# A change to a kernel

A Trainium2 kernel in raw Bass. Each change is traced through the code before it is run; then its result is given, and at the end why.

## The inputs

From the reference program:

~~~python
D_MODEL = 1024
BATCH = 1
SEQ = 512
DEPTH = 1
HEAD_DIM = 64
A_HEADS = D_MODEL // 128
B_HEADS = D_MODEL // 256
C_HEADS = D_MODEL // 256
A_DIM = A_HEADS * HEAD_DIM
B_DIM = B_HEADS * HEAD_DIM
C_DIM = C_HEADS * HEAD_DIM
D_MIX = A_DIM + B_DIM + C_DIM
IN_SPLITS = (A_DIM, A_DIM, A_DIM, A_HEADS, 2 * B_DIM, B_DIM, B_HEADS, B_HEADS, B_DIM, C_DIM, C_DIM, C_DIM, C_DIM)
IN_WIDTH = 3 * A_DIM + A_HEADS + 4 * B_DIM + 2 * B_HEADS + 4 * C_DIM
Q_BLOCK = 128
MLSTM_CHUNK = 64
HGRN_CHUNK = 16
MLSTM_CONV = 4
FFN_CONV = 3
D_FF = ((8 * D_MODEL // 3 + 255) // 256) * 256
EPS = 1e-6
ROPE_THETA = 10000.0
NORM_EPS = 1e-6
DIFF_HEADS = 4
DIFF_HEAD_DIM = 64
DIFF_V_DIM = 2 * DIFF_HEAD_DIM
DIFF_WIDTH = DIFF_HEADS * DIFF_V_DIM
DIFF_QK_COLS = DIFF_HEADS * 2 * DIFF_HEAD_DIM
MLA_HEADS = 4
MLA_NOPE = 128
MLA_ROPE = 64
MLA_V = 128
MLA_Q_RANK = 384
MLA_KV_RANK = 256
MLA_WIDTH = MLA_HEADS * MLA_V
IN_COLS = sum(SPLIT_SIZES)
_drawn_inputs = setup_inputs
def setup_inputs(seed=0):
    out = dict(first_inputs(seed))
    for name, value in second_inputs(seed + 1).items():
        if name != "x":
            out[name + "_2"] = value
    return out
def setup_inputs(seed=0):
    import zlib
    import numpy as np
    out = dict(_drawn_inputs(seed))
    spreads = {}
    factors = {'a_q_g': 5.184,
     'a_k_g': 5.099,
     'out_g': 4.174,
     'norm_ffn_g': 4.647,
     'ffn_conv_b': 4.396,
     'norm_in_2': 3.403,
     'diff_lambda_q1_2': 43.584,
     'diff_lambda_q2_2': 8.0,
     'diff_lambda_k2_2': 8.0,
     'diff_subln_2': 22.538,
     'mla_q_norm_2': 8.0,
     'mla_kv_norm_2': 8.0,
     'diff_lambda_k1_2': 8.0}
    for name, (base, spread) in spreads.items():
        noise = np.random.default_rng([zlib.crc32(name.encode()), seed]).standard_normal(out[name].shape)
        drawn = base * np.exp(spread * noise) if base else spread * noise
        out[name] = __import__('jax').numpy.asarray(drawn.astype(out[name].dtype))
    for name, factor in factors.items():
        out[name] = (out[name] * factor).astype(out[name].dtype)
    return out
~~~

## The kernel

This version passes the check below. Parts that the changes do not touch are left out, as marked.

~~~python
from contextlib import ExitStack
import numpy as np
import concourse.bass as bass
from concourse import mybir
F32 = mybir.dt.float32
F32R = mybir.dt.float32r
BF16 = mybir.dt.bfloat16
I32 = mybir.dt.int32
ACT = mybir.ActivationFunctionType
ALU = mybir.AluOpType
AX = mybir.AxisListType
P = 128
T = 512
NB = T // P
D = 1024
KD = D // P
HD = 64
AH, BH, CH = 8, 4, 4
LC = 16
NC = T // LC
DFF = 2816
FT = DFF // P
FHALF = (12, FT - 12)
# ... lines 24 to 29 left out
FIRST = 3
KIB = 1024
OFF_AQ, OFF_AK, OFF_AV, OFF_AF, OFF_BQK, OFF_BV, OFF_BI, OFF_BF, OFF_BO, OFF_CQ, OFF_CF, OFF_CI, OFF_CG, _ = (
    int(v) for v in np.cumsum([0, 512, 512, 512, 8, 512, 256, 4, 4, 256, 256, 256, 256, 256]))
OFF_DQ, OFF_DK, OFF_DV, OFF_DG, OFF_CQ2, OFF_CKV, OFF_KR, OFF_MG, OFF_GD, OFF_GM, _ = (
    int(v) for v in np.cumsum([0, 512, 512, 512, 512, 384, 256, 64, 512, 1024, 1024]))
# ... lines 36 to 46 left out
NCC = sum(n for _, n in CCOL.values())
# ... lines 48 to 51 left out
        at, n = CCOL[name]
# ... lines 53 to 70 left out
def two_blocks(nc, x_d, w_in_d, b_in_d, w_gate_d, w_out_d, w_up_d, w_down_d, pos_d, w_in2_d, lam_d, w_uq_d, w_ukv_d,
               w_pd_d, w_pm_d, w_out2_d, g_mix_d, g_fin_d, par_d, con_d, out_d):
    ctx = ExitStack()
    with ctx:
        base = 1152
        def sb(name, shape, dt, kib):
            return nc.alloc_sbuf_tensor_at(name, shape, dt, offset=base + int(round(kib * KIB)))
# ... lines 78 to 82 left out
        act_step, dve_step = (sem(n) for n in ("act_step", "dve_step"))
# ... lines 84 to 87 left out
        gate_ln, gate_m, gate_rows, gate_cols, gate_cols_out, negC_ready = (
            sem(n) for n in ("gate_ln", "gate_m", "gate_rows", "gate_cols", "gate_cols_out", "negC_ready"))
        hg_a, hg_a_used, hg_q, hg_att_s, hg_kdT_mm, hg_kdT_s = (
            sem(n) for n in ("hg_a", "hg_a_used", "hg_q", "hg_att_s", "hg_kdT_mm", "hg_kdT_s"))
        hg_vx, hg_u_mm, hg_u_s, hg_scan, hg_rep_mm, hg_dm, hg_in_mm, hg_o_mm, hg_n, hg_done = (
            sem(n) for n in ("hg_vx", "hg_u_mm", "hg_u_s", "hg_scan", "hg_rep_mm", "hg_dm", "hg_in_mm", "hg_o_mm", "hg_n", "hg_done"))
        nrm_sq, nrm_mm, nrm_rs, nrm_done, qk_done = (sem(n) for n in ("nrm_sq", "nrm_mm", "nrm_rs", "nrm_done", "qk_done"))
        conv_b, qkB_ready, ml_m_mm, ml_w, ml_e, ml_s_mm, ml_p, ml_o_mm, ml_o_s = (
# ... lines 96 to 99 left out
        ya_sq, ya_var, ya_rs, ya_n, ya_hi, ys_hi, y_lo = (sem(n) for n in ("ya_sq", "ya_var", "ya_rs", "ya_n", "ya_hi", "ys_hi", "y_lo"))
        n_sq, n_acc, n_mm, n_rs, col_mm, n_hi, n_lo = (sem(n) for n in ("n_sq", "n_acc", "n_mm", "n_rs", "col_mm", "n_hi", "n_lo"))
# ... lines 102 to 109 left out
        lat_sq, lat_rs, lat_t, lat_hi, lat_lo = (sem(n) for n in ("lat_sq", "lat_rs", "lat_t", "lat_hi", "lat_lo"))
# ... lines 111 to 124 left out
        con = sb("con", [P, NCC], F32, 96)
# ... lines 126 to 130 left out
        M = 104
        xtok = sb("xtok", [P, NB, D], F32, M + 28)
        htok = sb("htok", [P, NB, D], F32, M + 44)
# ... lines 134 to 142 stand in the diff
        qT = sb("qT", [P, 4, T], F32, M + 28)
        kT = sb("kT", [P, 4, T], F32, M + 36)
# ... lines 145 to 147 left out
        bv = sb("bv", [P, NB, BH, HD + 1], F32, M + 68.25)
        bo = sb("bo", [P, 2, T], F32, M + 72.5)
        cq = sb("cq", [P, 2, NC, LC + 1], F32, M + 76.5)
# ... lines 151 to 157 left out
        g2 = sb("g2", [96, T], F32, M + 104.75)
# ... lines 159 to 165 left out
        PM = [sb(f"PM{i}", [P, 1280], F32, M + 5 * i) for i in range(2)]
# ... lines 167 to 227 left out
        bank = [ctx.enter_context(nc.psum_tensor(f"bank{i}", [P, T], F32)) for i in range(6)]
        def cc(name, r=slice(0, P)):
            at, n = CCOL[name]
            return con[r, at:at + n]
# ... lines 232 to 245 left out
        colB = sm(32)
# ... lines 247 to 262 left out
        def chunk(name, *areas):
            parts, at = [], 0
# ... lines 265 to 274 left out
        tile_at = {}
        last_use = {}
        def tile(name, of=None):
            tile_at[name] = len(tiles)
            tiles.append(name)
            if of is not None:
                last_use[chunk_of[of]] = len(tiles) - 1
# ... lines 282 to 291 left out
        order = []
        def stage(*s):
            order.append(s)
# ... lines 295 to 302 left out
        def in_chunk(name, at):
            chunk(name, k_in[:, :, at:at + 256])
        for i in range(2):
# ... lines 306 to 315 stand in the diff
            for i in range(2):
                in_chunk(f"{kind}{i}", at + 256 * i)
        def in_tile(kind, i, of):
            if (kind, i) in tile_at:
                last_use[chunk_of[of]] = tile_at[kind, i]
# ... lines 321 to 417 stand in the diff
            chunk(f"wo_a{half}", k_out[:, 0:4, 512 * half:512 * half + 512])
        fox = [(qb, h) for qb in range(NB) for h in range(AH)]
        def attention(name, heads, norm, fill_at):
            n = NB * heads
            for u in range(n + 8):
# ... lines 423 to 441 left out
                for f in fill_at.get(u, []):
                    if f[0] in no_tile:
                        stage(*f)
                    elif len(f) == 3 and isinstance(f[2], int):
                        begin(*f)
                    elif len(f) == 3:
                        in_tile(*f)
# ... lines 449 to 464 stand in the diff
            stage("n_sq", 0, j)
            if j < KD // 2:
                stage("n_split", 0, j)
        stage("n_last", 0)
        for j in range(KD // 2, KD):
            stage("n_split", 0, j)
# ... lines 471 to 479 stand in the diff
            k0, nk = half * FHALF[0], FHALF[half]
            for j in range(KD):
                chunk(f"down{half}{j}", k_down[:, k0:k0 + nk, P * j:P * j + P])
# ... lines 483 to 499 left out
        for kind, at in (("dq", OFF_DQ), ("dk", OFF_DK), ("dv", OFF_DV)):
# ... lines 501 to 549 left out
        planned, order = order, []
        due = {last_use[c - FIRST]: c for c in range(FIRST, len(chunks))}
# ... lines 552 to 560 stand in the diff
        assert not due and not late
        landed = []
        for c, (name, parts, n) in enumerate(chunks):
            landed.append((landed[c - 2] if c >= 2 else 0) + 16 * sum(len(sources) for _, _, _, sources in parts))
# ... lines 565 to 575 left out
        def at_ring(name):
            return ring[tile_at[name] % 2]
        def v3(ap, b):
            return ap.rearrange("p (a b) -> p a b", b=b)
        def nslot(i, j):
            return (j + KD // 2) % KD if i == 0 else j
# ... lines 582 to 588 stand in the diff
        block = ctx.enter_context(nc.Block())
        @block.sync
        def _(sp):
            x_b = x_d.rearrange("(b p) d -> p b d", p=P)
            for b in range(NB):
                sp.dma_start(xtok[:, b, :], x_b[:, b, :]).then_inc(x_in[b], 16)
                if b == 0:
                    sp.dma_start(con[:, 0:P + 1], con_d[:, 0:P + 1]).then_inc(con_in, 16)
# ... lines 597 to 625 left out
        def _(pool):
# ... lines 627 to 637 left out
        def _(pe):
# ... lines 639 to 651 left out
            def open_bank(name):
                n = tile_at[name]
                if n >= 2:
                    pe.wait_ge(ring_free[n % 2], n // 2)
                return ring[n % 2]
            def channels(name, of, col, acts, nk=KD, part=0, before=None, turn=0, begun=0, until=None):
                out = at_ring(name) if begun else open_bank(name)
                wh, wl = weights(of, part)
                ah, al = acts
                pairs = [((wh[:, k, col:col + P], wl[:, k, col:col + P]), (ah[:, (k + turn) % KD, :], al[:, (k + turn) % KD, :]))
                         for k in range(begun, until or nk)]
                mm = product(out[:], pairs, before=before, first=(begun == 0), last=until is None)
                if until is None:
                    mm.then_inc(tile_done, 1)
            def tokens(name, of, i, acts, begun=0, until=2):
                out = at_ring(name) if begun else open_bank(name)
                wh, wl = weights(of)
                ah, al = acts
                for s in range(begun, until):
                    b = 2 * i + s
                    pairs = [((ah[:, k, b * P:b * P + P], al[:, k, b * P:b * P + P]), (wh[:, k, :], wl[:, k, :])) for k in range(KD)]
                    mm = product(out[:, 256 * s:256 * s + 256], pairs)
                if until == 2:
                    mm.then_inc(tile_done, 1)
# ... lines 676 to 681 left out
            for s in order:
# ... lines 683 to 696 left out
                elif kind in ("c_f", "c_q", "c_g", "b_o", "gates"):
                    def split(k):
# ... lines 699 to 721 stand in the diff
                    first = 0 if n == 0 else j
# ... lines 723 to 729 stand in the diff
                    pe.wait_ge(hg_q, 1)
# ... lines 731 to 733 left out
                elif kind == "hg_rep":
# ... lines 735 to 745 stand in the diff
                elif kind == "hg_u":
# ... lines 747 to 749 left out
                    pe.wait_ge(hg_vx, n + 1)
                    if n >= 2:
                        pe.wait_ge(hg_u_s, n - 1)
                    for hh in range(2):
                        mm = pe.matmul(bank[4 + n % 2][64 * hh:64 * hh + 64, :], kdT[:, p, b, 64 * hh:64 * hh + 64],
                                       Vx[2 * (n % 2) + hh][:], start=True, stop=True)
                    mm.then_inc(hg_u_mm, 1)
                elif kind == "hg_in":
                    p = s[1]
# ... lines 759 to 765 stand in the diff
                            mm = pe.matmul(bank[hh][r, b * P:b * P + P], ci[:, b, (2 * p + hh) * HD:(2 * p + hh + 1) * HD],
                                           Dm[hh][:, b, :], start=(b == 0), stop=False)
                    mm.then_inc(hg_in_mm, 1)
                elif kind == "hg_o":
                    p, b = s[1:]
                    pe.wait_ge(hg_scan, p + 1)
# ... lines 772 to 805 stand in the diff
                    h = s[1]
                    pe.wait_ge(ml_p, 4 * h + 4)
                    if h >= 1:
# ... lines 809 to 815 stand in the diff
                elif kind == "yb":
                    p = s[1]
                    out = open_bank(("yb", p))
# ... lines 819 to 852 left out
                elif kind == "fox_v":
# ... lines 854 to 858 left out
                    if qb % 2 == 0 and h % 4 == 0:
                        of = ("a_v", 2 * (h // 4) + qb // 2)
# ... lines 861 to 868 left out
                elif kind == "ya":
                    qb = s[1]
                    out = open_bank(("ya", qb))
                    pe.wait_ge(ya_n, qb + 1)
# ... lines 873 to 892 stand in the diff
                elif kind == "wo_b":
# ... lines 894 to 904 left out
                elif kind == "n_sum":
# ... lines 906 to 909 left out
                    pe.matmul(bank[0][:], cc("ones"), sacc[:], start=True, stop=True).then_inc(n_mm, 1)
                elif kind == "rs_col":
                    pe.wait_ge(n_rs, 2)
                    for b in range(NB):
                        mm = pe.matmul(bank[5][:, b:b + 1], rsn[:, b * P:b * P + P], con[:, 0:1], start=True, stop=True)
# ... lines 915 to 922 stand in the diff
                    def first(k):
                        pe.wait_ge(hid_lo, k0 + k + 1)
                    out = open_bank(s)
                    wh, wl = weights(f"down{half}{j}")
                    product(out[:], [((wh[:, k, :], wl[:, k, :]), (hidH[:, (k0 + k) % HSLOT, :], hidL[:, (k0 + k) % HSLOT, :]))
                                     for k in range(nk)], before=first if j == 0 else None).then_inc(tile_done, 1)
                elif kind in ("dq", "dk", "dg", "mg", "gd", "gm"):
                    def first(k):
                        pe.wait_ge(n_lo, KD + k + 1)
# ... lines 932 to 946 left out
                elif kind in ("qn", "qr", "kn"):
# ... lines 948 to 960 left out
                    first = 3 if kind == "kn" else 0
                    product(out[:], [(w, (latH[first + k][:], latL[first + k][:])) for k, w in enumerate(st)]).then_inc(tile_done, 1)
                elif kind == "mv":
# ... lines 964 to 966 left out
                    of = [w.rearrange("p k (h n) -> p k h n", h=4) for w in (wh, wl)]
# ... lines 968 to 1054 left out
                    def first(k):
                        pe.wait_ge(m_lo, k + 1)
# ... lines 1057 to 1066 left out
        def _(act):
# ... lines 1068 to 1073 left out
            def A(out, src, func, **more):
                home = {ACT.Exp: "natural_log_exp_and_others", ACT.Ln: "natural_log_exp_and_others", ACT.Silu: "silu_and_others",
                        ACT.Sin: "silu_and_others", ACT.Sigmoid: "sigmoid_and_others"}.get(func)
                if home is not None and home != loaded[0]:
                    loaded[0] = home
                    act.preload_act_table_set(home)
                return act.activation(out, src, func, **more)
            for s in order:
# ... lines 1082 to 1111 left out
                elif kind == "c_q":
                    p = s[1]
                    act.wait_ge(tile_done, upto(s))
                    A(cq[:, p, :, 0:LC], v3(at_ring(s)[:], LC), ACT.Silu, bias=pc("b_cq", p)).then_inc(bank_free(s), 1)
                elif kind == "c_g":
                    act.wait_ge(tile_done, upto(s))
                    A(cg[:, s[1], :], at_ring(s)[:], ACT.Silu, bias=pc("b_cg", s[1])).then_inc(bank_free(s), 1)
                elif kind == "b_o":
                    act.wait_ge(tile_done, upto(s))
                    A(bo[:, s[1], :], at_ring(s)[:], ACT.Sigmoid, bias=pc("b_bo", s[1])).then_inc(bank_free(s), 1)
# ... lines 1122 to 1128 stand in the diff
                    A(g1[:], g1[:], ACT.Exp, scale=-1.0).then_inc(act_step, 1)
                    act.wait_ge(act_step, step())
                    A(g1[:], g1[:], ACT.Ln, bias=1.0).then_inc(gate_ln, 1)
                elif kind == "gate_exp":
                    act.wait_ge(gate_m, 1)
                    A(g3[32:36, :], g3[32:36, :], ACT.Exp, scale=-1.0).then_inc(gate_rows, 1)
# ... lines 1135 to 1139 left out
                elif kind == "hg_att_out":
                    act.wait_ge(hg_a_used, LC)
                    act.wait_ge(hg_q, 1)
                    A(attS[:], bank[0][:], ACT.Identity).then_inc(hg_att_s, 1)
                elif kind == "hg_kdT":
                    p = s[1]
                    act.wait_ge(hg_kdT_mm, p + 1)
                    A(kdT[:, p].rearrange("p b d -> p (b d)"), bank[4 + p][:], ACT.Identity).then_inc(hg_kdT_s, 1)
                elif kind == "hg_u":
# ... lines 1149 to 1157 stand in the diff
                    if n >= 2:
                        act.wait_ge(nrm_done, n - 1)
                    if kind == "hg_sq":
                        act.wait_ge(hg_o_mm, i + 1)
                        for hh in range(2):
# ... lines 1163 to 1165 left out
                    else:
                        src = (qT if i < 4 else kT)[:, i % 4, :]
                        of = ("a_q" if i < 4 else "a_k", i % 4)
                        act.wait_ge(bank_free(of), drains(of))
                        A(scr[n % 2][:], src, ACT.Square).then_inc(nrm_sq, 1)
                elif kind in ("hg_y", "qk_norm"):
                    n = s[1] + (2 if kind == "qk_norm" else 0)
                    act.wait_ge(nrm_mm, n + 1)
                    A(scr[n % 2][:], nrm_bank(n)[:], ACT.Ln, bias=cc("eps"), scale=1.0 / HD).then_inc(act_step, 1)
                    act.wait_ge(act_step, step())
                    A(scr[n % 2][:], scr[n % 2][:], ACT.Exp, scale=-0.5).then_inc(nrm_rs, 1)
# ... lines 1177 to 1186 stand in the diff
                    act.wait_ge(act_step, step())
                    A(rsB, msB, ACT.Exp, scale=-0.5).then_inc(yb_rs, 1)
# ... lines 1189 to 1211 left out
                elif kind == "y_split":
                    i = s[1]
                    src = (bo if i < 2 else cg)[:, i % 2, :]
# ... lines 1215 to 1218 left out
                        act.wait_ge(tile_done, upto(("a_v", 3)))
# ... lines 1220 to 1224 left out
                elif kind == "n_sq":
                    i, j = s[1:]
                    src = ("wo_a", j) if i == 0 else ("down", 1, j)
                    act.wait_ge(bank_free(src), drains(src))
                    before = (KD - 1) * i + max(j - 2, 0)
# ... lines 1230 to 1391 left out
        def _(dve):
# ... lines 1393 to 1396 left out
            TT, TS, STT, CP = dve.tensor_tensor, dve.tensor_scalar, dve.scalar_tensor_tensor, dve.tensor_copy
# ... lines 1398 to 1402 left out
            for s in order:
# ... lines 1404 to 1498 left out
                elif kind == "decay":
# ... lines 1500 to 1503 left out
                    for part in range(3):
                        CP(negT[:], negC[:]).then_inc(dve_step, 1)
                        dve.wait_ge(dve_step, step())
                        CP(negB[32 * part:32 * part + 8, :], negT[:]).then_inc(negC_ready, 1)
                        dve.wait_ge(negC_ready, part + 1)
                        if part < 2:
                            TT(negC[:], negC[:], negT[:], ALU.subtract).then_inc(dve_step, 1)
# ... lines 1511 to 1528 stand in the diff
                    dve.wait_ge(hg_a, n + 1)
                    m = LC + 1 - j
                    ins = TT(q64[:, :, j:LC + 1], q64[:, :, j:LC + 1], f64[:, :, j:j + 1].broadcast_to([P, 64, m]), ALU.mult)
# ... lines 1532 to 1540 left out
                elif kind == "hg_rep":
                    p, hh = s[1:]
# ... lines 1543 to 1547 left out
                elif kind == "hg_vx":
# ... lines 1549 to 1552 left out
                    of = ("c_i", b // 2)
# ... lines 1554 to 1560 left out
                    ins.then_inc(hg_vx, 1)
                elif kind == "hg_scan":
                    p = s[1]
                    CP(Gx[:], cq[:, p, :, LC:LC + 1].rearrange("p c o -> p o c").broadcast_to([P, HD // 2, NC])).then_inc(dve_step, 1)
                    dve.wait_ge(dve_step, step())
# ... lines 1566 to 1572 stand in the diff
                            dve.wait_ge(dve_step, step())
                    ins.then_inc(hg_scan, 1)
                    dve.wait_ge(hg_scan, p + 1)
                elif kind == "hg_y":
                    p = s[1]
                    dve.wait_ge(nrm_rs, p + 1)
# ... lines 1579 to 1585 left out
                elif kind == "conv":
# ... lines 1587 to 1590 left out
                    dve.wait_ge(bank_free(("b_qk", t)), drains(("b_qk", t)))
                    TS(qkB[:, t, :], bqk[:, t, 0:T], pc("w_bconv", t), None, ALU.mult).then_inc(dve_step, 1)
                    dve.wait_ge(dve_step, step())
                    for k in range(1, 4):
                        ins = STT(qkB[:, t, :], bqk[:, t, k:k + T], pc("w_bconv", 4 * k + t), qkB[:, t, :], ALU.mult, ALU.add)
                        if k < 3:
# ... lines 1597 to 1620 stand in the diff
                    dve.wait_ge(ml_o_mm, h + 1)
                    CP(Oh[:].rearrange("p b e -> p (b e)"), bank[3][:, 0:260]).then_inc(ml_o_s, 1)
                    dve.wait_ge(ml_o_s, h + 1)
                    den = Oh[:, :, HD:HD + 1].rearrange("p b o -> p (b o)")
# ... lines 1625 to 1684 left out
                elif kind == "ya":
# ... lines 1686 to 1689 left out
                    TT(yt[:], v3(at_ring(s)[:], P), wide(pc("g_out", 0, 4), P), ALU.mult).then_inc(bank_free(s), 1)
                elif kind == "ya_l":
                    qb = s[1]
                    dve.wait_ge(ya_hi, qb + 1)
# ... lines 1694 to 1700 stand in the diff
                elif kind == "wo_a":
                    j = s[1]
                    dve.wait_ge(tile_done, upto(s))
                    dve.wait_ge(bank_free(("wo_b", j)), drains(("wo_b", j)))
                    TT(xT[:, j, :], xT[:, j, :], at_ring(s)[:], ALU.add).then_inc(bank_free(s), 1)
# ... lines 1706 to 1712 left out
                elif kind == "n_split":
                    i, j = s[1:]
                    src = ("wo_a", j) if i == 0 else ("down", 1, j)
# ... lines 1716 to 1978 left out
        at, n = PCOL[name]
# ... lines 1980 to 1983 left out
    for name, at, n in (("b_aq", OFF_AQ, 512), ("b_ak", OFF_AK, 512), ("b_bqk", OFF_BQK, 512), ("b_bo", OFF_BO, 256),
                        ("b_cq", OFF_CQ, 256), ("b_cf", OFF_CF, 256), ("b_cg", OFF_CG, 256)):
# ... lines 1986 to 1996 left out
    for row, at, n in ((0, OFF_AF, AH), (32, OFF_BI, BH), (64, OFF_BF, BH)):
# ... lines 1998 to 2015 left out
~~~

## The check

Each version is built for the chip and then run in the instruction-level simulator with its race detector on. The run must end, and the outputs must be finite and agree with the reference within bounds. A version can fail by a data race, a semaphore race, a deadlock, NaN or inf, wrong values, a read of memory that it has not written, or a refusal by the build. The simulator fills memory that was never written with NaN and refuses most reads of bytes that still belong to an earlier tile.

## Change 1, to the kernel above

~~~diff
--- before.py
+++ after.py
@@ -134,9 +134,9 @@
         zeros = sb("zeros", [P, T], BF16, M + 113.75)
         sqx = sb("sqx", [P, NB, D], F32, M + 12)
         gmix = sb("gmix", [P, D], F32, M)
-        U = sb("U", [P, HD, NC], F32, M)
+        U = [sb(f"U{i}", [P, HD, NC], F32, M + 44 * i) for i in range(2)]
         Gx = sb("Gx", [P, HD // 2, NC], F32, M + 8)
-        Ab = [sb(f"Ab{i}", [P, 2, T], F32, M + 12 + 4 * i) for i in range(2)]
+        Ab = [sb(f"Ab{i}", [P, 2, T], F32, M + (12, 16, 28, 32)[i]) for i in range(4)]
         Vx = [sb(f"Vx{i}", [P, 8, HD], F32, M + 12 + 2 * i) for i in range(4)]
         kd = sb("kd", [P, 2, NC, LC], F32, M + 20)
         kdT = sb("kdT", [P, 2, NB, P], F32, M + 24)
@@ -306,10 +306,10 @@
             chunk(f"c_f{i}", k_in[:, :, OFF_CF + P * i:OFF_CF + P * i + P])
         in_chunk("c_q", OFF_CQ)
         chunk("gates", w_gate_d)
+        in_chunk("c_i", OFF_CI)
         for i in range(2):
             in_chunk(f"b_qk{i}", OFF_BQK + 256 * i)
         in_chunk("c_g", OFF_CG)
-        in_chunk("c_i", OFF_CI)
         in_chunk("b_o", OFF_BO)
         in_chunk("b_v", OFF_BV)
         for kind, at in (("a_q", OFF_AQ), ("a_k", OFF_AK), ("a_v", OFF_AV)):
@@ -321,97 +321,121 @@
             else:
                 tile((kind, i), of)
             stage(kind, i)
-        def begin(kind, i, part):
-            if part == 0:
+        begun = {}
+        def begin(kind, i, until):
+            if (kind, i) not in begun:
                 tile((kind, i))
-            stage("begin", kind, i, part)
+            stage("begin", kind, i, begun.get((kind, i), 0), until)
+            begun[kind, i] = until
         att = iter(range(LC - 1, -1, -1))
+        def each(kind, *parts):
+            for p, b in parts:
+                stage(kind, p, b)
+        def first_half(kind, i, of):
+            begin(kind, i, 1 if kind in ("c_i", "b_v", "a_v") else KD // 2)
+        def two_halves(kind, i, of, between=(), after=()):
+            first_half(kind, i, of)
+            for s in between:
+                stage(*s)
+            in_tile(kind, i, of)
+            for s in after:
+                stage(*s)
+        def products(n):
+            for _ in range(n):
+                stage("hg_att", next(att))
         in_tile("c_f", 0, "c_f0")
         in_tile("c_f", 1, "c_f1")
         in_tile("c_q", 0, "c_q")
         in_tile("c_q", 1, "c_q")
         stage("hg_begin")
-        def attend(n):
-            for _ in range(n):
-                stage("hg_att", next(att))
+        products(2)
         in_tile("gates", 0, "gates")
-        attend(2)
-        in_tile("b_qk", 0, "b_qk0")
-        attend(3)
-        in_tile("b_qk", 1, "b_qk0")
-        attend(3)
-        in_tile("b_qk", 2, "b_qk1")
-        attend(3)
-        in_tile("b_qk", 3, "b_qk1")
-        attend(3)
-        in_tile("c_g", 0, "c_g")
-        attend(2)
-        in_tile("c_g", 1, "c_g")
+        products(1)
+        stage("gate_ln")
+        windows = iter(range(LC - 1, -1, -1))
+        for kind, i, of in (("c_i", 0, "c_i"), ("c_i", 1, "c_i"), ("b_qk", 0, "b_qk0"), ("b_qk", 1, "b_qk0"),
+                            ("b_qk", 2, "b_qk1"), ("b_qk", 3, "b_qk1"), ("c_g", 0, "c_g"), ("c_g", 1, "c_g")):
+            first_half(kind, i, of)
+            stage("hg_win", next(windows))
+            if (kind, i) < ("c_g", 0) or kind == "c_i" or (kind, i) == ("c_g", 0):
+                products(1)
+            in_tile(kind, i, of)
+            stage("hg_win", next(windows))
+            if kind != "c_g":
+                products(1)
+            if (kind, i) == ("b_qk", 3):
+                stage("conv", 0)
+            if (kind, i) == ("c_g", 0):
+                stage("conv", 1)
+        stage("hg_att_out")
+        first_half("b_o", 0, "b_o")
+        each("hg_kdT", (0, 0), (1, 0))
+        each("hg_vx", (0, 0), (0, 1))
+        in_tile("b_o", 0, "b_o")
+        stage("conv", 2)
+        first_half("b_o", 1, "b_o")
+        each("hg_u", (0, 0), (0, 1))
+        each("hg_vx", (0, 2), (0, 3))
+        each("hg_rep", (0, 0), (0, 1))
+        in_tile("b_o", 1, "b_o")
+        each("hg_u", (0, 2), (0, 3))
+        each("hg_vx", (1, 0), (1, 1))
+        stage("hg_scan", 0)
+        stage("conv", 3)
+        stage("conv_act")
+        first_half("b_v", 0, "b_v")
+        stage("hg_in", 0)
+        in_tile("b_v", 0, "b_v")
+        each("hg_o", (0, 0), (0, 1))
+        each("hg_u", (1, 0), (1, 1))
+        each("hg_vx", (1, 2), (1, 3))
+        first_half("b_v", 1, "b_v")
+        each("hg_o", (0, 2), (0, 3))
+        stage("hg_sq", 0)
+        in_tile("b_v", 1, "b_v")
+        each("hg_u", (1, 2), (1, 3))
+        stage("hg_scan", 1)
+        each("hg_rep", (1, 0), (1, 1))
+        first_half("a_q", 0, "a_q0")
+        stage("hg_y", 0)
+        in_tile("a_q", 0, "a_q0")
         stage("gate_math")
-        stage("hg_att_out")
-        stage("hg_kdT", 0)
-        stage("hg_kdT", 1)
-        in_tile("c_i", 0, "c_i")
+        first_half("a_q", 1, "a_q0")
+        stage("hg_in", 1)
+        each("hg_o", (1, 0))
         stage("gate_exp")
-        def each(kind, p, parts):
-            for i in parts:
-                stage(kind, p, i)
-        each("hg_vx", 0, (0, 1))
-        in_tile("c_i", 1, "c_i")
-        each("hg_u", 0, (0, 1))
-        each("hg_vx", 0, (2, 3))
-        in_tile("b_o", 0, "b_o")
+        in_tile("a_q", 1, "a_q0")
+        each("hg_o", (1, 1))
+        first_half("a_q", 2, "a_q1")
+        each("hg_o", (1, 2), (1, 3))
+        stage("hg_sq", 1)
+        in_tile("a_q", 2, "a_q1")
         stage("gate_cols")
-        each("hg_u", 0, (2, 3))
-        each("hg_rep", 0, (0, 1))
-        stage("hg_scan", 0)
-        stage("conv", 0)
-        in_tile("b_o", 1, "b_o")
-        each("hg_vx", 1, (0, 1))
-        stage("hg_in", 0)
-        each("hg_o", 0, (0, 1))
-        begin("b_v", 0, 0)
-        each("hg_o", 0, (2, 3))
-        stage("hg_sq", 0)
-        stage("conv", 1)
-        in_tile("b_v", 0, "b_v")
-        stage("hg_y", 0)
-        each("hg_u", 1, (0, 1))
-        each("hg_vx", 1, (2, 3))
-        stage("conv", 2)
-        in_tile("b_v", 1, "b_v")
-        each("hg_u", 1, (2, 3))
-        each("hg_rep", 1, (0, 1))
-        stage("hg_scan", 1)
-        stage("conv", 3)
-        stage("decay")
-        in_tile("a_q", 0, "a_q0")
-        stage("conv_act")
-        for part in range(3):
-            begin("a_q", 1, part)
-            if part == 0:
-                stage("hg_in", 1)
-            each("hg_o", 1, ((0,), (1,), (2, 3))[part])
-        stage("hg_sq", 1)
-        in_tile("a_q", 1, "a_q0")
         stage("hg_y", 1)
         stage("qk_sq", 0)
-        rest = [("a_q", 2, "a_q1"), ("a_q", 3, "a_q1")] + [("a_k", i, f"a_k{i // 2}") for i in range(4)]
-        rest += [("a_v", i, f"a_v{i // 2}") for i in (0, 2)]
-        for i, (kind, t, of) in enumerate(rest):
-            in_tile(kind, t, of)
+        def norm(i):
             stage("qk_norm", i)
             if i + 1 < 8:
                 stage("qk_sq", i + 1)
-            if 1 <= i <= BH:
-                stage("ml_o", i - 1)
-            if i < BH:
-                stage("ml", i)
-            if i == BH + 1:
-                stage("yb_norm")
-            if i >= BH + 2:
-                tile(("yb", i - BH - 2))
-                stage("yb", i - BH - 2)
+        for h, (kind, i, of) in enumerate([("a_q", 3, "a_q1")] + [("a_k", i, f"a_k{i // 2}") for i in range(4)]):
+            first_half(kind, i, of)
+            if h < BH:
+                stage("ml_m", h)
+            in_tile(kind, i, of)
+            if h >= 1:
+                stage("ml_o", h - 1)
+            if h < BH:
+                stage("ml_s", h)
+                norm(h)
+        stage("decay")
+        norm(4)
+        first_half("a_v", 0, "a_v0")
+        norm(5)
+        stage("yb_norm")
+        in_tile("a_v", 0, "a_v0")
+        norm(6)
+        first_half("a_v", 2, "a_v1")
+        norm(7)
         for half in range(2):
             chunk(f"wo_b{half}", k_out[:, 4:8, 512 * half:512 * half + 512])
         for half in range(2):
@@ -449,16 +473,17 @@
                     else:
                         tile(f)
                         stage(*f)
-        no_tile = ("y_split", "gate_act", "lat_t")
+        no_tile = ("y_split", "y_low", "gate_act", "lat_t")
         def wo_b(*js):
             return [("wo_b", j, f"wo_b{j // 4}") for j in js]
         attention("fox", AH, "ya", {
-            1: [("a_v", 1, 0)], 2: [("a_v", 1, "a_v0")], 3: [("a_v", 3, 0)], 4: [("a_v", 3, "a_v1"), ("y_split", 0)],
-            5: [("y_split", 1)], 6: [("wo_b", 0, 0), ("y_split", 2)], 7: [("y_split", 3)], 8: [("wo_b", 0, 1)], 9: wo_b(0),
-            10: [("wo_b", 1, 0)], 11: [("wo_b", 1, 1)], 13: wo_b(1), 14: [("wo_b", 2, 0)], 15: [("wo_b", 2, 1)], 16: wo_b(2),
-            17: [("wo_b", 3, 0)], 18: [("wo_b", 3, 1)], 19: wo_b(3), 22: [("wo_b", 4, 0)], 23: [("wo_b", 4, 1)], 24: wo_b(4),
-            34: [("wo_b", 5, 0), ("wo_b", 5, 1)], 36: wo_b(5) + [("wo_b", 6, 0), ("wo_b", 6, 1)], 37: wo_b(6),
-            38: [("wo_b", 7, 0), ("wo_b", 7, 1)] + wo_b(7)})
+            1: [("a_v", 2, "a_v1"), ("yb", 0), ("yb", 1), ("a_v", 1, 1)], 2: [("a_v", 1, "a_v0")], 3: [("a_v", 3, 1)],
+            4: [("y_split", 0), ("a_v", 3, "a_v1")], 5: [("y_low", 0), ("y_split", 1)], 6: [("y_low", 1), ("y_split", 2)],
+            7: [("y_low", 2), ("y_split", 3), ("wo_b", 0, 2)], 8: [("y_low", 3)], 9: [("wo_b", 0, 4)] + wo_b(0),
+            10: [("wo_b", 1, 2)], 11: [("wo_b", 1, 4)], 13: wo_b(1), 14: [("wo_b", 2, 2)], 15: [("wo_b", 2, 4)], 16: wo_b(2),
+            17: [("wo_b", 3, 2)], 18: [("wo_b", 3, 4)], 19: wo_b(3), 22: [("wo_b", 4, 2)], 23: [("wo_b", 4, 4)], 24: wo_b(4),
+            34: [("wo_b", 5, 2), ("wo_b", 5, 4)], 36: wo_b(5) + [("wo_b", 6, 2), ("wo_b", 6, 4)], 37: wo_b(6),
+            38: [("wo_b", 7, 2), ("wo_b", 7, 4)] + wo_b(7)})
         for j in range(KD):
             tile(("wo_a", j), f"wo_a{j // 4}")
             stage("wo_a", j)
@@ -471,9 +496,11 @@
         def up_pair(c):
             for kind, at in (("gate", 0), ("up", DFF)):
                 chunk(f"{kind}{c}", k_up[:, :, at + 256 * c:at + 256 * c + 256])
+                if (kind, c) == ("gate", 0):
+                    for i in range(2):
+                        begin(kind, i, KD // 2)
                 for i in (2 * c, 2 * c + 1):
-                    tile((kind, i), f"{kind}{c}")
-                    stage(kind, i)
+                    in_tile(kind, i, f"{kind}{c}")
                     if (kind, i) == ("gate", 0):
                         stage("n_sum", 0)
         def down_half(half):
@@ -552,9 +579,11 @@
         late = []
         for s in planned:
             order.append(s)
-            order += late
-            late = []
-            if s[0] != "begin" and s in tile_at and tile_at[s] in due:
+            drained = s[0] != "begin" and s in tile_at
+            if drained:
+                order += late
+                late = []
+            if drained and tile_at[s] in due:
                 c = due.pop(tile_at[s])
                 order.append(("w_hi", c))
                 late.append(("w_lo", c))
@@ -582,7 +611,8 @@
         def x_bank(b, half):
             return (ring + bank)[2 * b + half]
         def nrm_bank(n):
-            return bank[4 if n >= 1 else 2]
+            return bank[4]
+        SEG = (0, 512, 896, 1152)
         def score(b):
             return (bank[1][:, 0:T], bank[2][:, 0:T - P], bank[5][:, 0:T - 2 * P], bank[2][:, T - P:T])[b]
         HG = {("u", p, b): p * NB + b for p in range(2) for b in range(NB)}
@@ -699,23 +729,24 @@
                         if k % (KD // 2) == 0:
                             pe.wait_ge(h_lo, 2 * NB - 1 + k // (KD // 2))
                     if kind == "c_f":
-                        channels(s, f"c_f{s[1]}", 0, act, before=split if s[1] == 0 else None)
+                        channels(s, f"c_f{s[1]}", 0, act, before=split if s[1] == 0 else None, begun=begun.get(s, 0))
                     else:
-                        channels(s, kind, P * s[1], act)
+                        channels(s, kind, P * s[1], act, begun=begun.get(s, 0))
                 elif kind in ("b_qk", "a_q", "a_k"):
-                    channels((kind, s[1]), f"{kind}{s[1] // 2}", P * (s[1] % 2), act, begun=6 if s == ("a_q", 1) else 0)
+                    channels(s, f"{kind}{s[1] // 2}", P * (s[1] % 2), act, begun=begun.get(s, 0))
                 elif kind in ("c_i", "b_v"):
-                    tokens((kind, s[1]), kind, s[1], act, begun=1 if s == ("b_v", 0) else 0)
+                    tokens(s, kind, s[1], act, begun=begun.get(s, 0))
                 elif kind == "a_v":
-                    tokens((kind, s[1]), f"a_v{s[1] // 2}", s[1] % 2, act, begun=s[1] % 2)
+                    tokens(s, f"a_v{s[1] // 2}", s[1] % 2, act, begun=begun.get(s, 0))
                 elif kind == "gate_cols":
                     pe.wait_ge(gate_rows, 2)
+                    pe.wait_ge(hg_dm, 4)
                     for n, src in enumerate((g1, g3)):
                         for b in range(NB):
-                            mm = pe.transpose(bank[2][:, 16 * n + 4 * b:16 * n + 4 * b + 4], src[32:36, b * P:b * P + P],
+                            mm = pe.transpose(bank[3][:, 16 * n + 4 * b:16 * n + 4 * b + 4], src[32:36, b * P:b * P + P],
                                               con[32:36, 32:36])
                     mm.then_inc(gate_cols, 1)
-                elif kind == "hg_att":
+                elif kind == "hg_win":
                     j = s[1]
                     n = LC - 1 - j
                     pe.wait_ge(hg_a, n + 1)
@@ -723,7 +754,7 @@
                     row = CCOL["win"][0] + LC - 1 - j
                     for p in range(2):
                         mm = pe.matmul(v3(bank[0][64 * p:64 * p + 64, :], LC)[:, :, first:], con[:, row:row + 64],
-                                       v3(Ab[n % 2][:, p, :], LC)[:, :, first:], start=(n == 0), stop=(n == LC - 1))
+                                       v3(Ab[n % 4][:, p, :], LC)[:, :, first:], start=(n == 0), stop=(n == LC - 1))
                     mm.then_inc(hg_a_used, 1)
                 elif kind == "hg_kdT":
                     p = s[1]
@@ -735,11 +766,8 @@
                     p, hh = s[1:]
                     n = 2 * p + hh
                     pe.wait_ge(hg_att_s, 1)
-                    if n == 0:
-                        pe.wait_ge(gate_cols_out, 1)
                     if n >= 2:
                         pe.wait_ge(hg_dm, n - 1)
-                        pe.wait_ge(nrm_rs, 1)
                     at = slice(32 * n, 32 * n + LC)
                     pe.matmul(bank[2 + hh][:], cc("rep", at), attS[at, :],
                               start=True, stop=True).then_inc(hg_rep_mm, 1)
@@ -759,7 +787,6 @@
                     pe.wait_ge(hg_dm, 2 * p + 2)
                     if p == 1:
                         pe.wait_ge(hg_n, 2)
-                        pe.wait_ge(nrm_rs, 1)
                     for b in range(NB):
                         for hh in range(2):
                             r = slice(64 * hh, 64 * hh + 64)
@@ -772,34 +799,37 @@
                     for c in range(max(8 * b, 1), 8 * b + 8):
                         for hh in range(2):
                             r = slice(64 * hh, 64 * hh + 64)
-                            mm = pe.matmul(bank[hh][r, c * LC:c * LC + LC], U[r, :, c - 1], cq[r, p, c, 0:LC],
+                            mm = pe.matmul(bank[hh][r, c * LC:c * LC + LC], U[p][r, :, c - 1], cq[r, p, c, 0:LC],
                                            start=False, stop=(c == NC - 1))
                     if b == NB - 1:
                         mm.then_inc(hg_o_mm, 1)
                 elif kind in ("hg_y", "qk_norm"):
                     n = s[1] + (2 if kind == "qk_norm" else 0)
                     pe.wait_ge(nrm_sq, n + 1)
-                    if n == 1:
+                    if n == 0:
                         pe.wait_ge(hg_u_s, 2 * NB)
-                    if n >= 2:
+                    else:
                         pe.wait_ge(nrm_rs, n)
                     pe.matmul(nrm_bank(n)[:], cc("blk"), scr[n % 2][:], start=True, stop=True).then_inc(nrm_mm, 1)
-                elif kind == "ml":
+                elif kind == "ml_m":
+                    h = s[1]
+                    if h == 0:
+                        pe.wait_ge(hg_done, 2)
+                        pe.wait_ge(gate_rows, 2)
+                    else:
+                        pe.wait_ge(ml_w, 4 * h)
+                    pe.matmul(bank[0][:], con[32:36, 32 + h:33 + h].broadcast_to([4, P]), g2[32:36, :],
+                              start=True, stop=True).then_inc(ml_m_mm, 1)
+                elif kind == "ml_s":
                     h = s[1]
                     r = slice(64 * (h % 2), 64 * (h % 2) + 64)
                     if h == 0:
-                        pe.wait_ge(hg_done, 2)
                         pe.wait_ge(hg_dm, 4)
                         pe.wait_ge(hg_u_s, 2 * NB)
                         pe.wait_ge(qkB_ready, 1)
-                        pe.wait_ge(gate_rows, 2)
-                    if h >= 1:
-                        pe.wait_ge(ml_w, 4 * h)
-                    pe.matmul(bank[0][:], con[32:36, 32 + h:33 + h].broadcast_to([4, P]), g2[32:36, :],
-                              start=True, stop=True).then_inc(ml_m_mm, 1)
+                    else:
+                        pe.wait_ge(ml_p, 4 * h)
                     for b in range(NB):
-                        if h >= 1:
-                            pe.wait_ge(ml_p, 4 * h)
                         pe.matmul(score(b), qkB[r, 2 + h // 2, b * P:b * P + P], qkB[r, h // 2, b * P:T],
                                   start=True, stop=True).then_inc(ml_s_mm, 1)
                 elif kind == "ml_o":
@@ -809,7 +839,7 @@
                         pe.wait_ge(ml_o_s, h)
                     for tb in range(NB):
                         for b in range(tb + 1):
-                            at = (0, 512, 896, 1152)[b] + (tb - b) * P
+                            at = SEG[b] + (tb - b) * P
                             mm = pe.matmul(bank[3][:, 65 * tb:65 * tb + 65], PM[h % 2][:, at:at + P], bv[:, b, h, :],
                                            start=(b == 0), stop=(b == tb))
                     mm.then_inc(ml_o_mm, 1)
@@ -873,20 +903,25 @@
                     for j in range(4):
                         mm = pe.transpose(out[:, j * P:j * P + P], on[:, 2 * j:2 * j + 2, :], ident)
                     mm.then_inc(tile_done, 1)
-                elif kind == "begin" and s[1] == "a_v":
-                    tokens(s[1:3], f"a_v{s[2] // 2}", s[2] % 2, act, until=1)
-                elif kind == "begin" and s[1] == "b_v":
-                    tokens(s[1:3], "b_v", s[2], act, until=1)
-                elif kind == "begin" and s[1] == "a_q":
-                    channels(s[1:3], f"a_q{s[2] // 2}", P * (s[2] % 2), act, begun=2 * s[3], until=2 * s[3] + 2)
+                elif kind == "begin" and s[1] in ("a_v", "b_v", "c_i"):
+                    of = f"a_v{s[2] // 2}" if s[1] == "a_v" else s[1]
+                    tokens(s[1:3], of, s[2] % 2, act, begun=s[3], until=s[4])
+                elif kind == "begin" and s[1] in ("b_qk", "a_q", "a_k"):
+                    channels(s[1:3], f"{s[1]}{s[2] // 2}", P * (s[2] % 2), act, begun=s[3], until=s[4])
+                elif kind == "begin" and s[1] in ("c_f", "c_q", "c_g", "b_o", "gates"):
+                    channels(s[1:3], f"c_f{s[2]}" if s[1] == "c_f" else s[1], 0 if s[1] == "c_f" else P * s[2], act, begun=s[3], until=s[4])
+                elif kind == "begin" and s[1] == "gate":
+                    def first(k):
+                        pe.wait_ge(n_lo, k + 1)
+                    channels(s[1:3], "gate0", P * s[2], act, before=first, turn=KD // 2, begun=s[3], until=s[4])
                 elif kind == "begin":
-                    _, name, j, part = s
-                    out = at_ring((name, j)) if part else open_bank((name, j))
+                    _, name, j, k0, k1 = s
+                    out = at_ring((name, j)) if k0 else open_bank((name, j))
                     if j == 0:
-                        pe.wait_ge(y_lo, 2 * part + 2)
+                        pe.wait_ge(y_lo, k1)
                     wh, wl = weights(f"wo_b{j // 4}")
                     col = P * (j % 4)
-                    for k in (2 * part, 2 * part + 1):
+                    for k in range(k0, k1):
                         pe.matmul(out[:], wh[:, k, col:col + P], hH[:, 4 + k, :], start=(k == 0), stop=False)
                         pe.matmul(out[:], wh[:, k, col:col + P], hL[:, 4 + k, :], start=False, stop=False)
                         pe.matmul(out[:], wl[:, k, col:col + P], hH[:, 4 + k, :], start=False, stop=False)
@@ -915,8 +950,9 @@
                     mm.then_inc(col_mm, 1)
                 elif kind in ("gate", "up"):
                     def first(k):
-                        pe.wait_ge(n_lo, k + 1)
-                    channels(s, f"{kind}{s[1] // 2}", P * (s[1] % 2), act, before=first if s == ("gate", 0) else None, turn=KD // 2)
+                        pe.wait_ge(n_lo, KD // 2 + k + 1)
+                    channels(s, f"{kind}{s[1] // 2}", P * (s[1] % 2), act, before=first if s == ("gate", 0) else None, turn=KD // 2,
+                             begun=begun.get(s, 0))
                 elif kind == "down":
                     half, j = s[1:]
                     k0, nk = half * FHALF[0], FHALF[half]
@@ -1122,7 +1158,7 @@
                 elif kind == "gates":
                     act.wait_ge(tile_done, upto(s))
                     A(gz[:], at_ring(s)[0:96, :], ACT.Identity, bias=pc("b_gate", r=slice(0, 96))).then_inc(bank_free(s), 1)
-                elif kind == "gate_math":
+                elif kind == "gate_ln":
                     act.wait_ge(bank_free(("gates", 0)), drains(("gates", 0)))
                     A(g1[:], gz[:], ACT.Abs).then_inc(act_step, 1)
                     act.wait_ge(act_step, step())
@@ -1149,9 +1185,7 @@
                     p, b = s[1:]
                     n = HG["u", p, b]
                     act.wait_ge(hg_u_mm, n + 1)
-                    if p == 1:
-                        act.wait_ge(hg_o_mm, 1)
-                    A(U[:, :, 8 * b:8 * b + 8], bank[4 + n % 2][:].rearrange("p (c e) -> p e c", e=HD), ACT.Identity).then_inc(hg_u_s, 1)
+                    A(U[p][:, :, 8 * b:8 * b + 8], bank[4 + n % 2][:].rearrange("p (c e) -> p e c", e=HD), ACT.Identity).then_inc(hg_u_s, 1)
                 elif kind in ("hg_sq", "qk_sq"):
                     i = s[1]
                     n = i + (2 if kind == "qk_sq" else 0)
@@ -1177,10 +1211,12 @@
                 elif kind == "conv_act":
                     act.wait_ge(conv_b, 4)
                     A(qkB[:], qkB[:], ACT.Silu).then_inc(qkB_ready, 1)
-                elif kind == "ml":
+                elif kind == "ml_m":
                     h = s[1]
-                    act.wait_ge(ml_w, 4 * h + 4)
-                    A(PM[h % 2][:], PM[h % 2][:], ACT.Exp).then_inc(ml_e, 1)
+                    for b in range(NB):
+                        act.wait_ge(ml_w, 4 * h + b + 1)
+                        seg = PM[h % 2][:, SEG[b]:SEG[b] + T - P * b]
+                        A(seg, seg, ACT.Exp).then_inc(ml_e, 1)
                 elif kind == "yb_norm":
                     act.wait_ge(yb_var, 1)
                     A(msB, msB, ACT.Ln).then_inc(act_step, 1)
@@ -1511,18 +1547,18 @@
                             dve.wait_ge(dve_step, step())
                 elif kind == "gate_cols":
                     dve.wait_ge(gate_cols, 1)
-                    CP(colB, bank[2][:, 0:32]).then_inc(gate_cols_out, 1)
+                    CP(colB, bank[3][:, 0:32]).then_inc(gate_cols_out, 1)
                 elif kind == "hg_att":
                     j = s[1]
                     n = LC - 1 - j
-                    if n >= 2:
-                        dve.wait_ge(hg_a_used, n - 1)
+                    if n >= 4:
+                        dve.wait_ge(hg_a_used, n - 3)
                     q64 = cq[:].rearrange("p h c t -> p (h c) t")
                     f64 = cf[:].rearrange("p h c t -> p (h c) t")
                     k64 = ck[:].rearrange("p h c t -> p (h c) t")
                     d64 = kd[:].rearrange("p h c t -> p (h c) t")
                     t0 = 0 if n == 0 else j
-                    TT(Ab[n % 2][:].rearrange("p h (c t) -> p (h c) t", t=LC)[:, :, t0:], q64[:, :, t0:LC],
+                    TT(Ab[n % 4][:].rearrange("p h (c t) -> p (h c) t", t=LC)[:, :, t0:], q64[:, :, t0:LC],
                        k64[:, :, j:j + 1].broadcast_to([P, 64, LC - t0]), ALU.mult).then_inc(hg_a, 1)
                     TT(d64[:, :, j:j + 1], q64[:, :, LC:LC + 1], k64[:, :, j:j + 1], ALU.mult).then_inc(dve_step, 1)
                     dve.wait_ge(dve_step, step())
@@ -1566,7 +1602,7 @@
                     dve.wait_ge(hg_u_s, NB * (p + 1))
                     g = Gx[:].rearrange("p e c -> p (e c)")
                     for e in range(2):
-                        u = U[:, 32 * e:32 * e + 32, :].rearrange("p e c -> p (e c)")
+                        u = U[p][:, 32 * e:32 * e + 32, :].rearrange("p e c -> p (e c)")
                         ins = dve.tensor_tensor_scan(u, g, u, 0.0, ALU.mult, ALU.add)
                         if e == 0:
                             ins.then_inc(dve_step, 1)
@@ -1597,24 +1633,25 @@
                             ins.then_inc(dve_step, 1)
                             dve.wait_ge(dve_step, step())
                     ins.then_inc(conv_b, 1)
-                elif kind == "ml":
+                elif kind == "ml_m":
                     h = s[1]
-                    segs = (0, 512, 896, 1152)
                     dve.wait_ge(ml_m_mm, h + 1)
                     if h >= 2:
                         dve.wait_ge(ml_o_mm, h - 1)
                     for b in range(NB):
                         w = T - P * b
-                        TS(PM[h % 2][:, segs[b]:segs[b] + w], bank[0][:, b * P:T], colB[:, 4 * b + h:4 * b + h + 1], 0.0,
+                        TS(PM[h % 2][:, SEG[b]:SEG[b] + w], bank[0][:, b * P:T], colB[:, 4 * b + h:4 * b + h + 1], 0.0,
                            ALU.add, ALU.min).then_inc(ml_w, 1)
-                    dve.wait_ge(ml_e, h + 1)
                     for b in range(NB):
-                        TT(PM[h % 2][:, segs[b]:segs[b] + P], PM[h % 2][:, segs[b]:segs[b] + P], cc("tri"), ALU.mult).then_inc(dve_step, 1)
+                        dve.wait_ge(ml_e, 4 * h + b + 1)
+                        TT(PM[h % 2][:, SEG[b]:SEG[b] + P], PM[h % 2][:, SEG[b]:SEG[b] + P], cc("tri"), ALU.mult).then_inc(dve_step, 1)
                         dve.wait_ge(dve_step, step())
+                elif kind == "ml_s":
+                    h = s[1]
                     for b in range(NB):
                         w = T - P * b
-                        dve.wait_ge(ml_s_mm, 4 * h + 4)
-                        seg = PM[h % 2][:, segs[b]:segs[b] + w]
+                        dve.wait_ge(ml_s_mm, 4 * h + b + 1)
+                        seg = PM[h % 2][:, SEG[b]:SEG[b] + w]
                         STT(seg, score(b), HD ** -0.5, seg, ALU.mult, ALU.mult).then_inc(ml_p, 1)
                 elif kind == "ml_o":
                     h = s[1]
@@ -1694,7 +1731,7 @@
                     t = slice(qb * P, qb * P + P)
                     low(hH[:, 0:4, t], yt[:], hL[:, 0:4, t]).then_inc(y_lo, 1)
                     dve.wait_ge(y_lo, 4 + qb + 1)
-                elif kind == "y_split":
+                elif kind == "y_low":
                     i = s[1]
                     dve.wait_ge(ys_hi, i + 1)
                     low(hH[:, 4 + i, :], (bo if i < 2 else cg)[:, i % 2, :], hL[:, 4 + i, :]).then_inc(y_lo, 1)
~~~

### Trace

1. Hunks in order.
- Buffers: `U` becomes two 8 KiB tensors at M and M+44. `Ab` becomes four 4 KiB tensors at M+12, 16, 28, 32.
- Chunks: `c_i` moves ahead of `b_qk`.
- Schedule: `begin` takes `until`; `hg_win` is split from `hg_att`; `ml` becomes `ml_m` and `ml_s`; `decay` and `yb` move later.
- Fill table: `y_low` is split from `y_split`.
- `up_pair`: the first two gate tiles are begun early.
- `late`: `w_lo` now waits for a drained stage.
- Banks: `nrm_bank` is always bank 4; `gate_cols` uses bank 3.
- PE: `begin` covers more kinds, `Ab[n % 4]`, several waits dropped, `ml_m`/`ml_s` waits.
- ACT: `U[p]` without `hg_o_mm`; the exp of PM runs per segment.
- DVE: `hg_a_used` distance is 4; `ml_e` and `ml_s_mm` waits are per segment; `y_low`.

2. `U` and `Ab` sizes. U is 64·32·4 = 8192 bytes, so U[0] is M..M+8 and U[1] is M+44..M+52. `Ab` 2 and 3 fill M+28..M+36, over `xtok` and `qT`. `qT` is filled by drains of `a_q`. Those drains wait on `tile_done` from matmuls issued after the last `hg_win`, and the Trainium skill says MATMULs complete in program order, so this overlay closes. `kd` (M+20..24) and `kdT` (M+24..28) stay clear. The tenant of M+44 is on lines left out, and so is any early constant there; that remains open.

3. Product counts. `products` runs 2 + 1 = 3 times before the loop. In the loop the first `products(1)` fires for seven of eight tiles and the second for six: 3+7+6 = 16. Windows: 8·2 = 16. Trip n=4 of DVE waits `hg_a_used` ≥ 1 and window 0 precedes it on PE. n=5 waits for 2. The last, n=15, waits for 12; windows 0..11 are before it. Window t needs `hg_a` ≥ t+1, product t being staged earlier. No cycle.

4. Could `Vx` overwrite a live Ab? Vx0,1 cover M+12..16 = Ab[0], last read by window 12. Vx2,3 cover Ab[1], last read by window 13. DVE's product 15 has only waited for 12 windows, and `c_i` is now drained before the last windows. An explicit wait inside `hg_vx` would close it, but its first lines are left out. Undecided.

5. Split tiles. `channels` passes `first=(begun == 0)` and increments `tile_done` only when `until is None`; the ring bank is not shared with `hg_win` (bank 0). For `tokens`, half 0 is finished before half 1 starts its own group, so the clearing of bits by the second start does no harm. Tile order around attention is a_v0, a_v2, yb0, yb1, a_v1, a_v3, each finished before the next but one opens, as far as the printed fills show. Gate: begun with k 0..3 waiting `n_lo` 1..4, then the remainder waiting `KD // 2 + k + 1` = 5..8. That agrees if `product` counts its own pairs from 0, which is on a left-out line.

6. Weight splits. Chunk 3 (gates): hi after c_f0, lo after c_f1. Chunk 4 (c_i): hi after c_f1, lo after c_q0. Chunk 5: hi after c_q1, lo after gates, ahead of b_qk0's first half. Each `w_lo` precedes its first use.

7. HGRN banks. `hg_y` n=0 now uses bank 4 and waits `hg_u_s` ≥ 8, so all copies out of banks 4 and 5 are complete; n≥1 waits `nrm_rs` ≥ n. `hg_rep` no longer shares bank 2 with the norm, so its lost `nrm_rs` wait is not needed. `gate_cols` writes bank 3 after `hg_dm` ≥ 4, that is after `hg_rep(1,1)` was read. The next writer of bank 3 is `ml_o`, behind `ml_p`, which DVE raises after its copy of colB. U[0] is not overwritten by p=1, so the lost `hg_o_mm` wait closes.

8. mLSTM order. PE `ml_m` h=0 waits `hg_done` 2; h=1 waits `ml_w` 4. DVE `ml_m` h=2 waits `ml_o_mm` 1, from ml_o(0) at iteration 1. `ml_s` h waits `ml_p` 4h, from DVE's previous head. ACT's segments are waited one at a time: `ml_e` 4h+b+1. Segments 0..512, 512..896, 896..1152, 1152..1280 are disjoint. No deadlock, and these waits fit.

9. Does the finer wait on scores hold? DVE: `dve.wait_ge(ml_s_mm, 4 * h + b + 1)` then `STT(seg, score(b), HD ** -0.5, seg, ...)`. PE: four matmuls in `for b in range(NB)`, each `.then_inc(ml_s_mm, 1)`, with no wait between them. From `score`: b=0 is bank 1, b=1 is `bank[2][:, 0:T - P]`, b=2 is bank 5, b=3 is `bank[2][:, T - P:T]`. So b=1 and b=3 share bank 2 on all 128 partitions.
 - h=0, b=0: wait 1, bank 1; later matmuls go to banks 2, 5, 2. Fine.
 - h=0, b=1: wait 2, DVE reads bank 2 columns 0..383. Matmul b=3 writes bank 2 columns 384..511 and is covered only by value 4. Nothing orders the read with that write, in either direction.
 - b=2: wait 3, bank 5, fine. b=3: wait 4, fine.
 - h=1 waits at 6 for b=1, h=3 at 14; the same gap.
 
 The old line waited 4h+4 for every b, which ordered all four matmuls ahead of every read.

10. Is disjointness of columns a defence? The Trainium skill's PSUM page says two engines on one bank × quadrant collide even at disjoint columns, and asks for guards by bank. Does another wait hide it? The `ml_e` waits concern ACT's exp; `ml_p` gates only the next head's matmuls. DVE may arrive after all four are done if exp is slow, but no semaphore requires it. On an isolated-rate estimate, DVE's b=0 read lasts roughly as long as the second matmul, so its b=1 read can start with the matmuls of b=2 and b=3 outstanding. The suspicion is followed to a failure.

11. Remaining places. `y_low` i raises `y_lo`; `begin` for wo_b 0 waits k1 = 2, then 4, with y_low 0,1 staged at 5,6 and 2,3 at 7,8. `ya_l` waits 4+qb+1, still consistent. y_split 0 ahead of the end of a_v 3 on ACT delays ACT only until PE ends a_v 3. `yb` now runs with attention begun; its source buffer is left out.

12. Weighing. The open overlays (steps 2 and 4) rest on unseen lines. The bank 2 overlap is printed in full: an unordered VectorE read and TensorE write of one PSUM bank, at head 0. If the detector judges conflicts by bytes alone or only by actual simultaneity, it could escape. The forecast is a data race of the PSUM bank kind at `ml_s`.

Verdict before the run: it fails with a data race (chance of passing: 27 in 100).

### Result

The version failed with a data race.

~~~text
PsumBankConflict: PSUM bank conflict (core 0): DVE READ(bank2) and the earlier PE WRITE(bank2) both use PSUM bank 4, partitions 0-31, and nothing orders them: the earlier instruction is PE instruction #884 and engine DVE is only synchronized with PE instructions through #882.
Prior Instruction I-1474 :  PE Matmult out=[dt.float32@bank2_set+384:[[512, 128], [1, 128]]] in=[dt.float32@qkB_87_set+384:[[2048, 64], [1, 128]], dt.float32@qkB_87_set+1408:[[2048, 64], [1, 128]]] start_tensor_calc=True stop_tensor_calc=True tile_size=(64, 128) tile_position=(0, 0)  update:S[ml_s_mm]++1
Current Instruction I-8423 : DVE TensorScalarPtr wait:S[ml_s_mm]>=2 out=[dt.float32@PM0_108_set+512:[[1280, 128], [1, 384]]] in=[dt.float32@bank2_set:[[512, 128], [1, 384]], 0.125, dt.float32@PM0_108_set+512:[[1280, 128], [1, 384]]] op0=AluOpType.mult reverse0=False op1=AluOpType.mult reverse1=False apply_transpose=False is_tensor_scalar_addr=False is_scalar_tensor_tensor=True is_tensor_tensor_scan=False negate_second_output=False  update:S[ml_p]++1
~~~

## Trying a fix

Step 9 found this fault: I-1474 is the b=3 score matmul into bank 2 columns 384..511, counted only by `ml_s_mm` 4, while DVE I-8423 reads columns 0..383 for b=1 after `ml_s_mm` >= 2. The repair makes every read after b=0 wait for all four.

~~~diff
--- before.py
+++ after.py
@@ -1651,5 +1651,5 @@
                     for b in range(NB):
                         w = T - P * b
-                        dve.wait_ge(ml_s_mm, 4 * h + b + 1)
+                        dve.wait_ge(ml_s_mm, 4 * h + (4 if b else 1))
                         seg = PM[h % 2][:, SEG[b]:SEG[b] + w]
                         STT(seg, score(b), HD ** -0.5, seg, ALU.mult, ALU.mult).then_inc(ml_p, 1)
~~~

For each head, b=0 still reads bank 1 after one matmul, and no later matmul of the head touches that bank. Reads of banks 2 and 5 follow all four writes, and PE starts the next head's scores only at `ml_p` 4h. The four matmuls never wait for this head's reads, so no cycle arises. The risk is a second fault hidden behind this one, likely in the attention fills or the early gate tiles, whose waits are partly left out. Chance of passing: 72 in 100.

The patched version passed the check.

The run confirms that the wait of 4 orders the bank 2 and bank 5 reads, and no second fault showed, but the patched version was not run on a chip. It cures the fault. It gives up the overlap of the b=1 read with the b=2 and b=3 matmuls and keeps the early b=0 read. PE could instead hold the b=3 matmul until `ml_p` reaches `4 * h + 2`; that was not tried.

## Why change 1 failed

The rule that decides the case is the one on the Trainium skill's PSUM page: accesses of two engines are kept apart by bank and 32-partition quadrant, not by column. Before the change, `dve.wait_ge(ml_s_mm, 4 * h + 4)` on every read protected the shared bank.

A chip would be harmed whenever the two overlap: that page measured a TensorE write against a VectorE read as `PSUM_COLLISION`, mostly with wrong read data. How often they would overlap here was not measured.

The trace in hindsight. Step 9 decided it, and step 10 supplied the bank rule; both match the message.

Step 2 is false in "The tenant of M+44 is on lines left out": `htok = sb("htok", [P, NB, D], F32, M + 44)` is printed, 16 KiB over M+44..M+60, so `U[1]` lies on its first 8 KiB.

The patched version keeps the `U[1]`, `Ab` and `Vx` overlays of steps 2 and 4 and passes, so those doubts are settled for the simulator only; the ordering lines stay left out. Step 5's `product` count and step 11's `yb` source also rested on left-out lines. Step 10's comparison of read and matmul durations was a guess, and the finding does not need it. Step 10 is also false in "`ml_p` gates only the next head's matmuls": `ml_o` of the same head waits `pe.wait_ge(ml_p, 4 * h + 4)`. No `ml_p` wait stands between the four score matmuls of one head, so the conclusion holds.

To carry over. When a wait for a whole batch of matmuls is split into one wait per output, map each output to its PSUM bank and 32-partition quadrants. A read needs every matmul of the batch that writes its bank in a quadrant it reads to be ordered with it, even where the columns are disjoint.
